# A change to a kernel

A Trainium2 kernel in raw Bass. Each change is traced through the code before it is run; then its result is given, and at the end why.

## The inputs

From the reference program:

~~~python
D_MODEL = 1024
BATCH = 1
SEQ = 512
DEPTH = 1
HEAD_DIM = 64
MOBA_HEADS = 8
MOBA_BLOCK = 256
MOBA_TOPK = 3
SWA_Q_HEADS = 8
SWA_KV_HEADS = 2
SWA_WINDOW = 128
N_REL_BUCKETS = 32
REL_MAX_DISTANCE = 2048
D_FF = 4 * D_MODEL
Q_CHUNK = 128
NORM_EPS = 1e-6
MOBA_WIDTH = MOBA_HEADS * HEAD_DIM
SWA_Q_WIDTH = SWA_Q_HEADS * HEAD_DIM
SWA_KV_WIDTH = SWA_KV_HEADS * HEAD_DIM
N_ATTN_HEADS = MOBA_HEADS + SWA_Q_HEADS
IN_WIDTH = 3 * MOBA_WIDTH + SWA_Q_WIDTH + 2 * SWA_KV_WIDTH + 2 * D_MODEL
kernel_name = "hybrid_moba_swa_gated_block"
_drawn_inputs = setup_inputs
def setup_inputs(seed: int = 0) -> dict:
    key = jax.random.key(seed)
    ks = jax.random.split(key, 20)
    f32 = jnp.float32
    nrm = lambda k, shape, s: jax.random.normal(k, shape, f32) * s
    return {
        "x": nrm(ks[0], (BATCH, SEQ, D_MODEL), 1.0),
        "rel_bias": nrm(ks[1], (N_REL_BUCKETS, N_ATTN_HEADS), 0.5),
        "g_mix": 1.0 + nrm(ks[2], (DEPTH, D_MODEL), 0.02),
        "w_in": nrm(ks[3], (DEPTH, D_MODEL, IN_WIDTH), D_MODEL ** -0.5),
        "b_gate": nrm(ks[4], (DEPTH, 2 * D_MODEL), 0.02),
        "q_norm_a": 1.0 + nrm(ks[5], (DEPTH, HEAD_DIM), 0.02),
        "k_norm_a": 1.0 + nrm(ks[6], (DEPTH, HEAD_DIM), 0.02),
        "q_norm_b": 1.0 + nrm(ks[7], (DEPTH, HEAD_DIM), 0.02),
        "k_norm_b": 1.0 + nrm(ks[8], (DEPTH, HEAD_DIM), 0.02),
        "sinks": nrm(ks[9], (DEPTH, SWA_Q_HEADS), 0.5),
        "w_branch_a": nrm(ks[10], (DEPTH, MOBA_WIDTH, D_MODEL), MOBA_WIDTH ** -0.5),
        "w_branch_b": nrm(ks[11], (DEPTH, SWA_Q_WIDTH, D_MODEL), SWA_Q_WIDTH ** -0.5),
        "w_out": nrm(ks[12], (DEPTH, D_MODEL, D_MODEL), D_MODEL ** -0.5),
        "g_ffn": 1.0 + nrm(ks[13], (DEPTH, D_MODEL), 0.02),
        "w_ff1": nrm(ks[14], (DEPTH, D_MODEL, D_FF), D_MODEL ** -0.5),
        "w_ff2": nrm(ks[15], (DEPTH, D_FF, D_MODEL), D_FF ** -0.5),
    }
def setup_inputs(seed=0):
    import zlib
    import numpy as np
    out = dict(_drawn_inputs(seed))
    spreads = {}
    factors = {'g_mix': 8.0,
     'b_gate': 8.0,
     'q_norm_a': 8.0,
     'k_norm_a': 8.0,
     'q_norm_b': 8.0,
     'k_norm_b': 8.0,
     'sinks': 29.841,
     'g_ffn': 8.669}
    for name, (base, spread) in spreads.items():
        noise = np.random.default_rng([zlib.crc32(name.encode()), seed]).standard_normal(out[name].shape)
        drawn = base * np.exp(spread * noise) if base else spread * noise
        out[name] = __import__('jax').numpy.asarray(drawn.astype(out[name].dtype))
    for name, factor in factors.items():
        out[name] = (out[name] * factor).astype(out[name].dtype)
    return out
~~~

## The kernel

This version passes the check below. Parts that the changes do not touch are left out, as marked.

~~~python
import numpy as np
import concourse.bass as bass
from concourse import mybir
from contextlib import ExitStack
D, S, HD, DFF = 1024, 512, 64, 4096
P = 128
KT = D // P
QT = S // P
NBUCKET, MAXDIST, WINDOW = 32, 2048, 128
EPS = 1e-6
MASK = -1e30
NH = 16
N_QKV, N_GATE, N_BRANCH, N_OUT = 18, 16, 8, 8
G_GATE = N_QKV
G_BRANCH = G_GATE + N_GATE
G_OUT = G_BRANCH + N_BRANCH
G_FF = G_OUT + N_OUT
CHUNKS, TILES = 8, 4
N_FF = CHUNKS * TILES
G_DOWN = G_FF + N_FF
N_SLABS = G_DOWN + N_FF
# ... lines 22 to 27 stand in the diff
QKV_KIND = ["va"] * N_VA + ["k", "q", "q", "q", "q"] + ["k", "q"] * 4 + ["v"]
QKV_TILE = [None] * N_VA + [0, 1, 2, 3, 4] + [5, 9, 6, 10, 7, 11, 8, 12] + [0]
FIRST_A = 9
Y_B, Y_A = 1, 9
C_MIX, C_FFN, C_BGATE, C_NORM, C_SINK, N_PAR = 0, 8, 16, 32, 36, 44
T_A, T_B, N_TAB = 0, 640, 1024
B11, B12, B21, B22 = range(4)
PRODUCTS = 7
X_BANK, Z_BANK, Y_BANK = 0, 2, 4
BANK_OF = [X_BANK, Z_BANK, Y_BANK, X_BANK, Z_BANK, Y_BANK, Z_BANK]
READ_LAST = [3, 6, 5, 0, 1, 2, 4]
OPENS = (0, 1, 2)
SUM_OF = [None, 1, 3, 0, 3, 1, 2]
SLOT = [0, 1, 2, 3, 0, 1, 2]
FREED_BY = [4, 5, 6, 3, 0, 1, 2]
# ... lines 43 to 47 left out
LAST_T_UNITS, LAST_B_UNITS = (1, 6), (0, 2, 3, 4, 5)
STEPS = 4 * NH // 2
def norm_column(slab):
    return C_NORM + (0 if slab < FIRST_A else 2) + (QKV_KIND[slab] == "q")
def build(nc, x_t, slabs, params, table, onehot, tab_dram, out):
    F32, R = mybir.dt.float32, mybir.dt.float32r
    ALU, ACT = mybir.AluOpType, mybir.ActivationFunctionType
    ctx = ExitStack()
    with ctx:
        def sb(name, shape, dt):
            return ctx.enter_context(nc.sbuf_tensor(name, shape, dt))
        def two(name, shape):
            at = nc.sbuf_base
            first = sb(name, shape, R)
            return first, nc.alloc_sbuf_tensor_at(name + "_again", shape, F32, offset=at)
# ... lines 63 to 69 stand in the diff
        qk_lo, qk_lo_again = two("qk_lo", [P, 13, S])
        v_parts = sb("v_parts", [P, 5, D], R)
        vb_parts = v_parts[:, 0, :].rearrange("p (r a d) -> p r a d", r=QT, a=4)
        va_parts = v_parts[:, 1:5, :].rearrange("p j n -> p (j n)").rearrange(
            "p (r t a d) -> p r t a d", r=QT, t=4, a=4)
        va_hi_part = [va_parts[:, r, :, :, :].rearrange("p t a d -> p (t a) d")[:, 0::2, :] for r in range(QT)]
        va_lo_part = [va_parts[:, r, :, :, :].rearrange("p t a d -> p (t a) d")[:, 1::2, :] for r in range(QT)]
        store = sb("store", [P, 16, S], F32)
        pt_hi = sb("pt_hi", [P, QT, S], R)
        pt_lo, pt_lo_again = two("pt_lo", [P, QT, S])
        y_both = sb("y_both", [P, S], F32)
        probs = sb("probs", [P, 4, S], F32)
        bias_m = sb("bias_m", [P, 4, S], F32)
        r_all = sb("r_all", [P, S], F32)
        ident = sb("ident", [P, P], F32)
        ones = sb("ones", [P, 1], F32)
        head_ones = pt_lo[:, 1, 0:P]
        par = sb("par", [P, N_PAR], F32)
        softmax = sb("softmax", [P, 3, 8], F32)
# ... lines 89 to 120 left out
        slab_2, slab_3 = (G_FF + 2) % WS, (G_FF + 3) % WS
        last_from = unit_from[:6] + [raw_b[B11]]
        last_hi = [unit_hi[0], w_hi[:, slab_2, :], w_hi[:, slab_3, :], unit_hi[3], unit_hi[1], unit_hi[2], unit_hi[0]]
        last_lo = [unit_lo[0], w_lo[:, slab_2, :], w_lo[:, slab_3, :], unit_lo[3], unit_lo[1], unit_lo[2], unit_lo[0]]
        def w_slot(k, c):
            return last_hi[k] if isinstance(c, int) and c == CHUNKS - 1 and k in (1, 2) else None
        def unit_at(k, c):
            if isinstance(c, int) and c == CHUNKS - 1:
# ... lines 129 to 135 left out
        a11, a12, a21, a22 = u_block(0, 0), u_block(1, 0), u_block(0, 1), u_block(1, 1)
        s_2, s_3 = halves(x_lo_again[:, 7, :]), halves(x_hi_again[:, 7, :])
        s_4 = halves(y_both[:, :])
        u_from = [a11, s_2, a21, a12, s_3, s_4, a22]
        sums = [[store[:, 8 + 2 * (m + 2 * (j // 2)) + j % 2, :] for m in range(2)] for j in range(4)]
        common = [pt_lo_again[:, 2 + m, :] for m in range(2)]
        x1_rows = store[:, 8:16, :].rearrange("p (t a) n -> p t (a n)", a=2)
        ms2, r2 = softmax[:, 0, 0:QT], softmax[:, 1, 0:QT]
        arrived = [sem(f"slab_arrived{i}") for i in range(RAW)]
        x_arrived = [sem(f"x_arrived{i}") for i in range(KT)]
        par_arrived = sem("par_arrived")
        tab_arrived = sem("tab_arrived")
        tab_stored = sem("tab_stored")
        bias_arrived = [sem(f"bias_arrived{i}") for i in range(4)]
        out_stored = sem("out_stored")
# ... lines 151 to 156 stand in the diff
        xsq_ready, xsum_ready = sem("xsq_ready"), sem("xsum_ready")
        va_hi_ready, va_lo_ready = sem("va_hi_ready"), sem("va_lo_ready")
        r_col_ready = sem("r_col_ready")
        xsum_hi_ready, xsum_lo_ready = sem("xsum_hi_ready"), sem("xsum_lo_ready")
        first_arrived = [sem("first_arrived0"), sem("first_arrived1")]
        first_ready = sem("first_ready")
        rest_ready = sem("rest_ready")
        ms_done, ms_ready, r_root_ready, r_ready = (sem(n) for n in ("ms_done", "ms_ready", "r_root_ready", "r_ready"))
        tab_done, tab_copied = sem("tab_done"), sem("tab_copied")
        hot_ready, tabw_hi_ready, tabw_lo_ready = sem("hot_ready"), sem("tabw_hi_ready"), sem("tabw_lo_ready")
        pre_ready, pre_v_ready = sem("pre_ready"), sem("pre_v_ready")
        sq_ready, ss_done, ss_read = sem("sq_ready"), sem("ss_done"), sem("ss_read")
        sq_lo_ready = sem("sq_lo_ready")
        root_ready, fix_ready = sem("root_ready"), sem("fix_ready")
# ... lines 171 to 176 left out
        pv_done, y_part_ready, y_sum_ready = sem("pv_done"), sem("y_part_ready"), sem("y_sum_ready")
        y_hi_ready, y_lo_ready = sem("y_hi_ready"), sem("y_lo_ready")
        gate_ready = sem("gate_ready")
        part_ready, m_ready = sem("part_ready"), sem("m_ready")
        m_hi_ready, m_lo_ready = sem("m_hi_ready"), sem("m_lo_ready")
        x2_arrived = [sem(f"x2_arrived{i}") for i in range(KT)]
        x1_hi_ready, x1_lo_ready = sem("x1_hi_ready"), sem("x1_lo_ready")
        x1t_done, x1_rows_ready = sem("x1t_done"), sem("x1_rows_ready")
        ms2_ready, r2_ready = sem("ms2_ready"), sem("r2_ready")
        relu_ready, u_ready, s_ready = sem("relu_ready"), sem("u_ready"), sem("s_ready")
        u_hi_ready, u_lo_ready = sem("u_hi_ready"), sem("u_lo_ready")
        b_arrived = [sem(f"b_arrived{i}") for i in range(4)]
        t_ready, t_lo_ready, b_lo_ready = sem("t_ready"), sem("t_lo_ready"), sem("b_lo_ready")
        unit_hi_ready = sem("unit_hi_ready")
# ... lines 191 to 196 stand in the diff
            return sum(kind == "v" for kind in QKV_KIND[:slab])
        def read(g):
            return g - N_QKV + 1
        def acc(g):
            return bank[(0, 1, 2, 6, 7)[g % 5]]
        def is_v(g):
            return QKV_KIND[g] == "v"
        N_QK, N_V = qk_count(N_QKV), v_count(N_QKV)
        LAST_Q, LAST_V = N_QKV - 2, N_QKV - 1
        def ss_bank(n):
            return bank[3 + n % 2] if n < N_QK - 1 else acc(LAST_Q - 2)
        def va_tile(r):
            return acc(r)[:, :].rearrange("p (h d) -> p h d", h=2 * N_VA)
        def key_tiles(i, qt):
# ... lines 211 to 262 left out
        def unit_count(k, c):
            order = LAST_UNITS if isinstance(c, int) and c == CHUNKS - 1 else range(PRODUCTS)
# ... lines 265 to 269 left out
        def freed_count(k, c):
            by = (LAST_FREED_BY if isinstance(c, int) and c == CHUNKS - 1 else FREED_BY)[k]
# ... lines 272 to 274 left out
        def tokens(j, m):
            return m + 2 * (j // 2)
        HALVES = [slice(0, S // 2), slice(S // 2, S)]
        def factor(j, m):
            t = tokens(j, m)
            return r2[:, t:t + 1]
        def load_first(engine, g):
            engine.dma_start(w_raw[:, g, 0:FIRST * P], slabs[g][:, 0:FIRST * P]).then_inc(first_arrived[g], 16)
        def load_rest(engine, g):
            engine.dma_start(w_raw[:, g, FIRST * P:D], slabs[g][:, FIRST * P:D]).then_inc(arrived[g], 16)
        block = ctx.enter_context(nc.Block())
        @block.sync
        def _(sp):
            def load_slab(g):
                if g >= RAW:
# ... lines 290 to 295 stand in the diff
            def load_bias(i):
                if i >= 4:
                    sp.wait_ge(max_ready, 8 * (i // 2 - 1))
                else:
                    sp.wait_ge(tab_stored, 16)
                at, n = (T_B, 2 * P) if i < 8 else (T_A, S)
                src = bass.AP(tensor=tab_dram.tensor, offset=i * N_TAB + at, ap=[[1, P], [1, n]])
                sp.dma_start(bias_m[:, i % 4, 0:n], src).then_inc(bias_arrived[i % 4], 16)
            sp.dma_start(par[:, :], params).then_inc(par_arrived, 16)
            for k in range(KT):
                if k == 4:
                    load_first(sp, 1)
                    load_rest(sp, 1)
                sp.dma_start(store[:, k, :], x_t[k]).then_inc(x_arrived[k], 16)
            sp.dma_start(hot, onehot).then_inc(tab_arrived, 16)
            sp.dma_start(tabw[0:NBUCKET, :], table).then_inc(tab_arrived, 16)
            def load_down(b, src):
                sp.dma_start(raw_b[b], src).then_inc(b_arrived[b], 16)
            def slab_of(c, g):
                if isinstance(c, int):
                    return slabs[c * TILES + g]
                at = sp.snap(c * TILES + g)
                return slabs[bass.ds(at, 1)].rearrange("a p n -> (a p) n")
            for g in range(2, G_FF + AHEAD):
                if g == 16:
                    sp.wait_ge(tab_copied, 2)
                    sp.dma_start(tab_dram, tab).then_inc(tab_stored, 16)
                if g == 17:
                    for i in range(4):
                        load_bias(i)
                if g >= G_GATE + 7 and (g - G_GATE - 3) % 2 == 0 and g - G_GATE - 3 < NH:
                    load_bias(g - G_GATE - 3)
                    load_bias(g - G_GATE - 2)
                if G_BRANCH + 6 <= g < G_OUT + 6:
                    n = g - G_BRANCH - 6
                    sp.wait_ge(acc_read, read(G_BRANCH + n))
                    sp.dma_start(store[:, n, :], x_t[n]).then_inc(x2_arrived[n], 16)
                if G_OUT + 5 <= g < G_OUT + 9:
                    if g == G_OUT + 5:
                        sp.wait_ge(max_ready, 2 * STEPS)
                        sp.wait_ge(slab_done, G_OUT)
                    b = (B11, B12, B22, B21)[g - G_OUT - 5]
                    load_down(b, slabs[G_DOWN + b])
# ... lines 339 to 345 stand in the diff
                sp.wait_ge(done, count)
                load_down(b, src)
            def loads(c, ups):
                for j in ups:
                    load_up(j, c)
                reload(B11, product_done, product_count(2, 1, c), c)
                reload(B12, product_done, product_count(4, 1, c), c)
                reload(B22, b_lo_ready, c * 3 + 3, c)
                reload(B21, t_lo_ready, c * 4 + 4, c)
            with sp.Fori(0, CHUNKS - 2) as c:
                loads(c, range(AHEAD, AHEAD + TILES))
            loads(CHUNKS - 2, [AHEAD])
            def store_part(count, j, m, part):
                sp.wait_ge(out_ready, count)
                at = slice(S * (j % 2) + part.start, S * (j % 2) + part.stop)
                sp.dma_start(out[tokens(j, m)][:, at], sums[j][m][:, part]).then_inc(out_stored, 16)
# ... lines 362 to 365 left out
            sp.wait_ge(out_stored, 16 * 9)
        @block.gpsimd
        def _(pool):
# ... lines 369 to 373 left out
            pool.wait_ge(w_hi_ready, 1)
            pool.tensor_scalar(w_hi[:, 0, FIRST * P:D], w_raw[:, 0, FIRST * P:D], 1.0, 0.0,
                               ALU.mult, ALU.add).then_inc(w_hi_ready, 1)
            def split_lo(g, count):
                pool.wait_ge(w_hi_ready, count)
                pool.tensor_tensor(w_lo[:, g % WS, :], w_raw[:, g % RAW, :],
                                   w_hi[:, g % WS, :].bitcast(F32), ALU.subtract).then_inc(w_lo_ready, 1)
            def qk_split_lo(g):
                t, n = QKV_TILE[g], qk_count(g)
                pool.wait_ge(qk_hi_ready, n + 1)
                pool.tensor_tensor(qk_lo[:, t, :], pre[n % 2], qk_hi[:, t, :].bitcast(F32),
                                   ALU.subtract).then_inc(qk_lo_ready, 1)
# ... lines 386 to 391 left out
            def y_lo(p):
                pool.wait_ge(y_hi_ready, p + 1)
                pool.tensor_tensor(qk_lo[:, y_tile(p), :], y_both[:, :], qk_hi[:, y_tile(p), :].bitcast(F32),
                                   ALU.subtract).then_inc(y_lo_ready, 1)
            pool.wait_ge(w_lo_ready, 3)
            for s in range(4, G_GATE + 2):
                split_lo(s, s + 3)
                if s - 4 >= N_VA:
                    qk_split_lo(s - 4)
            for step in range(STEPS + 1):
                if step >= 1:
                    normalise(step - 1)
                if step == 4:
                    qk_split_lo(LAST_Q)
                if step >= 3 and step % 2:
                    s = G_GATE + 2 + (step - 3) // 2
                    split_lo(s, s + 3)
                if step >= 8 and step % 4 == 0:
# ... lines 410 to 419 stand in the diff
                pool.tensor_tensor(low, from_, high.bitcast(F32), ALU.subtract).then_inc(b_lo_ready, 1)
            def chunk_lows(c):
                down_lo(0, c)
                up_lo(3, c)
                up_lo(4, c)
                down_lo(3, c)
                up_lo(5, c)
                up_lo(6, c)
                down_lo(5, c)
            def last_lows(c):
                down_lo(0, c)
                up_lo(3, c)
                pool.wait_ge(s_ready, c * 4 + 4)
                down_lo(2, c)
                pool.wait_ge(u_lo_ready, u_count(2, c))
                down_lo(3, c)
                down_lo(4, c)
                pool.wait_ge(u_lo_ready, u_count(3, c))
                down_lo(5, c)
            with pool.Fori(0, CHUNKS - 1) as c:
                chunk_lows(c)
            last_lows(CHUNKS - 1)
        @block.scalar
        def _(act):
            def split_hi(g, c=0):
                act.wait_ge(arrived[g % RAW], 16 * (g // RAW + 1) + c * (16 * TILES // RAW))
                if g >= WS:
                    act.wait_ge(slab_done, c * TILES + (g - WS + 1))
                act.activation(w_hi[:, g % WS, :], w_raw[:, g % RAW, :], ACT.Copy).then_inc(w_hi_ready, 1)
            def hi_part(g, part, loaded):
                act.wait_ge(loaded, 16)
                act.activation(w_hi[:, g, part], w_raw[:, g, part], ACT.Copy).then_inc(w_hi_ready, 1)
            load_first(act, 0)
            act.preload_act_table_set("natural_log_exp_and_others")
            load_rest(act, 0)
            act.wait_ge(par_arrived, 16)
            for k in range(KT):
                if k == 0:
                    hi_part(0, slice(0, FIRST * P), first_arrived[0])
                if k == 4:
                    act.wait_ge(w_hi_ready, 2)
                    hi_part(1, slice(0, FIRST * P), first_arrived[1])
                    hi_part(1, slice(FIRST * P, D), arrived[1])
                act.wait_ge(x_arrived[k], 16)
                act.activation(x_hi[:, k, :], store[:, k, :], ACT.Copy,
                               scale=par[:, C_MIX + k:C_MIX + k + 1]).then_inc(x_hi_ready, 1)
# ... lines 466 to 477 left out
            def power(out_, square, in_, ready, count):
                act.activation(out_, in_, ACT.Ln).then_inc(ready, 1)
                act.wait_ge(ready, count - 2)
                act.activation(out_, out_, ACT.Exp, scale=-0.5).then_inc(ready, 1)
                act.wait_ge(ready, count - 1)
                act.activation(square, out_, ACT.Square).then_inc(ready, 1)
            def qkv_hi(g):
# ... lines 485 to 488 left out
                act.activation(qk_hi[:, t, :], pre[n % 2], ACT.Copy).then_inc(qk_hi_ready, 1)
            def v_hi(g):
                act.wait_ge(vt_done, v_count(g) + 1)
                act.activation(vb_parts[:, :, 0::2, :],
                               bank[5][:, :].rearrange("p (t e d) -> p t e d", t=QT, e=2),
                               ACT.Copy).then_inc(v_hi_ready, 1)
# ... lines 495 to 500 left out
            def va_hi(r):
                act.wait_ge(slab_done, N_VA)
                act.wait_ge(r_col_ready, QT)
                act.activation(va_hi_part[r], va_tile(r), ACT.Copy,
                               scale=r_col[:, r:r + 1]).then_inc(va_hi_ready, 1)
# ... lines 506 to 512 left out
            def table_hi():
                act.wait_ge(tab_arrived, 32)
                act.wait_ge(const_ready, 3)
                act.activation(tabw_hi, tabw, ACT.Copy).then_inc(tabw_hi_ready, 1)
                for h in range(2):
                    act.activation(hot_r[h], hot[:, S * h:S * h + S], ACT.Copy).then_inc(hot_ready, 1)
# ... lines 519 to 528 left out
            def exps(step):
                for u, i, e, qt in units(step):
                    n = P * key_tiles(i, qt)[1]
                    if i < 8:
                        if u >= 4:
                            act.wait_ge(pt_done, u - 3)
                        act.activation(probs[:, u % 4, n:n + 1], par[:, C_SINK + i:C_SINK + i + 1],
                                       ACT.Copy).then_inc(sink_ready, 1)
# ... lines 537 to 539 left out
                    act.activation(probs[:, u % 4, 0:n], probs[:, u % 4, 0:n], ACT.Exp, scale=-1.0,
                                   bias=neg[:, u % 8:u % 8 + 1],
                                   accum_out=den[:, u % 8:u % 8 + 1]).then_inc(exp_ready, 1)
            def probs_t_hi(step):
                for u, i, e, qt in units(step):
                    keys = key_columns(i, qt)
                    act.wait_ge(pt_done, u + 1)
                    act.activation(pt_hi[:, slot(u), keys], bank[5 + e][:, keys], ACT.Copy).then_inc(pt_hi_ready, 1)
# ... lines 548 to 552 left out
            def y_parts(p):
                for i in (2 * p, 2 * p + 1):
# ... lines 555 to 557 left out
                    act.activation(y_part(i), y_bank(i % 2)[HD:P, :], ACT.Copy).then_inc(y_part_ready, 1)
            def y_hi(p):
                act.wait_ge(y_sum_ready, 2 * p + 2)
                act.activation(qk_hi[:, y_tile(p), :], y_both[:, :], ACT.Copy).then_inc(y_hi_ready, 1)
# ... lines 562 to 584 left out
            for n in range(N_BRANCH):
# ... lines 586 to 589 left out
                act.activation(x_hi[:, n, :], tmp_a, ACT.Copy).then_inc(m_hi_ready, 1)
            def x1_rows_copy(n):
                act.wait_ge(x1t_done, n + 1)
                act.activation(x1_rows[:, :, P * n:P * n + P], bank[n % 5][:, :].rearrange("p (t n) -> p t n", t=QT),
                               ACT.Copy).then_inc(x1_rows_ready, 1)
            for n in range(N_OUT):
                split_hi(G_OUT + n + 2)
                act.wait_ge(acc_read, read(G_OUT + n))
                act.activation(qk_hi[:, n, :], store[:, n, :], ACT.Copy,
                               scale=par[:, C_FFN + n:C_FFN + n + 1]).then_inc(x1_hi_ready, 1)
                if n:
                    x1_rows_copy(n - 1)
            def relu(j, c):
                act.wait_ge(slab_done, c * TILES + (G_FF + j + 1))
                act.activation(u_raw[:, j % TILES, :], bank[7 - j % 2][:, :], ACT.Relu).then_inc(relu_ready, 1)
            def square(j, c):
                act.wait_ge(relu_ready, c * TILES + (j + 1))
                u = u_raw[:, j % TILES, :]
                act.activation(u, u, ACT.Square).then_inc(u_ready, 1)
            def down_hi(k, c):
                from_, high, _ = unit_at(k, c)
                if k in T_UNITS:
                    act.wait_ge(t_ready, c * 4 + {1: 2, 2: 1, 4: 3, 6: 4}[k])
                else:
                    act.wait_ge(b_arrived[{0: B11, 3: B21, 5: B22}[k]], c * 16 + 16)
                if high is w_slot(k, c):
                    act.wait_ge(slab_done, c * TILES + (G_FF + k + 2))
                else:
                    act.wait_ge(product_done, freed_count(k, c))
                act.activation(high, from_, ACT.Copy).then_inc(unit_hi_ready, 1)
            def u_part_hi(k, c):
                if k in (1, 2, 4, 5):
                    act.wait_ge(s_ready, c * 4 + {4: 1, 2: 2, 1: 3, 5: 4}[k])
# ... lines 623 to 628 stand in the diff
            def chunk(c, first=False):
                down_hi(0, c)
                down_hi(1, c)
# ... lines 632 to 637 stand in the diff
                    mean_squares(0)
                    mean_squares(1)
# ... lines 640 to 645 stand in the diff
                if first:
                    mean_squares(2)
                    mean_squares(3)
                relu(3, c)
                square(3, c)
# ... lines 651 to 657 stand in the diff
                square(4, c)
                down_hi(5, c)
                down_hi(6, c)
            def last_chunk(c):
# ... lines 662 to 667 stand in the diff
                square(2, c)
                u_part_hi(0, c)
                down_hi(1, c)
                u_part_hi(4, c)
                relu(3, c)
                square(3, c)
                down_hi(2, c)
                for k in (1, 2, 3):
                    u_part_hi(k, c)
                down_hi(4, c)
                u_part_hi(5, c)
                down_hi(5, c)
                u_part_hi(6, c)
                down_hi(6, c)
            relu(0, 0)
            split_hi(G_FF + 2)
            square(0, 0)
            x1_rows_copy(KT - 1)
            chunk(0, first=True)
            with act.Fori(1, CHUNKS - 1) as c:
                chunk(c)
            last_chunk(CHUNKS - 1)
        @block.vector
        def _(dve):
            dve.memset(ones[:, :], 1.0 / D).then_inc(const_ready, 1)
# ... lines 693 to 696 left out
            dve.memset(mean_ones.bitcast(F32), 1.0 / D)
# ... lines 698 to 705 left out
            def split_first(g):
                part = slice(0, FIRST * P)
                dve.wait_ge(w_hi_ready, 2 * g + 1)
                dve.tensor_tensor(w_lo[:, g, part], w_raw[:, g, part], w_hi[:, g, part].bitcast(F32),
                                  ALU.subtract).then_inc(first_ready, 1)
            def split_rest(g):
                part = slice(FIRST * P, D)
                dve.wait_ge(w_hi_ready, 2 * g + 2)
                dve.tensor_tensor(w_lo[:, g, part], w_raw[:, g, part], w_hi[:, g, part].bitcast(F32),
                                  ALU.subtract).then_inc(rest_ready, 1)
            for k in range(KT):
# ... lines 717 to 724 left out
                dve.scalar_tensor_tensor(out=x_lo[:, k, :], in0=store[:, k, :],
                                         scalar=par[:, C_MIX + k:C_MIX + k + 1],
                                         in1=x_hi[:, k, :].bitcast(F32), op0=ALU.mult,
                                         op1=ALU.subtract).then_inc(x_lo_ready, 1)
            def split_lo(g, lots):
                dve.wait_ge(w_hi_ready, g + 3)
                dve.tensor_tensor(w_lo[:, g % WS, :], w_raw[:, g % RAW, :],
                                  w_hi[:, g % WS, :].bitcast(F32), ALU.subtract).then_inc(w_lo_ready, lots)
            split_lo(2, 2)
            for k in range(1, KT):
                if k == KT - 2:
                    split_lo(3, 1)
# ... lines 737 to 739 left out
                if k == KT - 1:
                    dve.tensor_tensor(x_sum_hi, x_sum, xsq[k % 4], ALU.add).then_inc(xsum_hi_ready, 1)
                dve.tensor_tensor(x_sum, x_sum, xsq[k % 4], ALU.add).then_inc(xsum_ready, 1)
            dve.wait_ge(xsum_hi_ready, 1)
            dve.wait_ge(xsum_ready, KT - 1)
            dve.tensor_tensor(x_sum_lo, x_sum, x_sum_hi.bitcast(F32), ALU.subtract).then_inc(xsum_lo_ready, 1)
            def refine(out_, root_, square, x, ready, count):
# ... lines 747 to 749 left out
                dve.scalar_tensor_tensor(out=out_, in0=out_, scalar=1.5, in1=root_, op0=ALU.add,
                                         op1=ALU.mult).then_inc(ready, 1)
            def qk_split_squares(g):
# ... lines 753 to 756 left out
                dve.tensor_tensor(sq_lo[n % 2], sq[n % 2], sq_hi[n % 2].bitcast(F32),
                                  ALU.subtract).then_inc(sq_lo_ready, 1)
            def x_mean_square():
                dve.wait_ge(ms_done, 1)
                dve.tensor_scalar(r_inv_sq, bank[5][:, :], EPS, None, ALU.add).then_inc(ms_ready, 1)
# ... lines 762 to 766 left out
                for r in range(QT):
                    if r:
                        dve.wait_ge(r_col_ready, r)
                    dve.tensor_tensor_reduce(out=diagonal, in0=r_all[:, P * r:P * r + P], in1=ident[:, :], scale=1.0,
                                             scalar=0.0, op0=ALU.mult, op1=ALU.add,
                                             accum_out=r_col[:, r:r + 1]).then_inc(r_col_ready, 1)
            def va_lo(r):
                dve.wait_ge(va_hi_ready, r + 1)
                dve.scalar_tensor_tensor(out=va_lo_part[r], in0=va_tile(r), scalar=r_col[:, r:r + 1],
                                         in1=va_hi_part[r].bitcast(F32), op0=ALU.mult,
                                         op1=ALU.subtract).then_inc(va_lo_ready, 1)
            def qk_mean(g):
# ... lines 779 to 782 left out
                dve.scalar_tensor_tensor(out=mean_sq[n % 2], in0=r_inv_sq, scalar=EPS, in1=ss_bank(n)[:, :],
                                         op0=ALU.mult, op1=ALU.add).then_inc(ss_read, 1)
# ... lines 785 to 805 left out
            def v_split_lo(g):
                t = QKV_TILE[g]
                dve.wait_ge(v_hi_ready, v_count(g) + 1)
                dve.tensor_tensor(vb_parts[:, :, 1::2, :],
                                  bank[5][:, :].rearrange("p (t e d) -> p t e d", t=QT, e=2),
                                  vb_parts[:, :, 0::2, :].bitcast(F32),
                                  ALU.subtract).then_inc(v_lo_ready, 1)
# ... lines 813 to 818 left out
            for g in range(N_VA, N_QKV):
                if g in (10, 11):
                    table_half(g - 10)
                if g == 8:
                    dve.wait_ge(tabw_hi_ready, 1)
                    dve.tensor_tensor(tabw_lo, tabw, tabw_hi.bitcast(F32), ALU.subtract).then_inc(tabw_lo_ready, 1)
# ... lines 825 to 832 left out
            def scores_max(u, i, e, qt):
# ... lines 834 to 840 left out
                dve.tensor_tensor_reduce(
                    out=probs[:, u % 4, 0:n], in0=scores_at(step, e), in1=bias_m[:, i % 4, bias_columns(i, n)],
                    scale=-1.0, scalar=par[:, C_SINK + i:C_SINK + i + 1] if i < 8 else 3e38,
                    op0=ALU.add, op1=ALU.min, accum_out=neg[:, u % 8:u % 8 + 1]).then_inc(max_ready, 1)
# ... lines 845 to 848 left out
            def probs_t_lo(u, i, e, qt):
                keys = key_columns(i, qt)
                dve.wait_ge(pt_hi_ready, u + 1)
                dve.tensor_tensor(pt_lo[:, slot(u), keys], bank[5 + e][:, keys], pt_hi[:, slot(u), keys].bitcast(F32),
                                  ALU.subtract).then_inc(pt_lo_ready, 1)
# ... lines 854 to 857 left out
            def y_sums(p):
                for i in (2 * p, 2 * p + 1):
# ... lines 860 to 862 left out
                    dve.tensor_tensor(y_both[HEADS[i % 2], ::-1], y_bank(i % 2)[0:HD, :], y_part(i),
                                      ALU.add).then_inc(y_sum_ready, 1)
            def y_lo(p):
                dve.wait_ge(y_hi_ready, p + 1)
                dve.tensor_tensor(qk_lo[:, y_tile(p), :], y_both[:, :], qk_hi[:, y_tile(p), :].bitcast(F32),
                                  ALU.subtract).then_inc(y_lo_ready, 1)
# ... lines 869 to 887 left out
            for n in range(N_BRANCH):
# ... lines 889 to 897 left out
                if g + 2 == LATE:
                    dve.wait_ge(w_hi_ready, LATE + 3)
                    dve.wait_ge(w_lo_ready, LATE - 1)
                    dve.tensor_tensor(w_lo[:, LATE % WS, :], w_raw[:, LATE % RAW, :],
                                      w_hi[:, LATE % WS, :].bitcast(F32), ALU.subtract).then_inc(w_lo_ready, 1)
                dve.wait_ge(part_ready, n + 1)
                dve.wait_ge(acc_read, read(g))
                dve.tensor_tensor(tmp_a, tmp_a, tmp_b, ALU.add).then_inc(m_ready, 1)
                dve.wait_ge(m_hi_ready, n + 1)
                dve.tensor_tensor(x_lo[:, n, :], tmp_a, x_hi[:, n, :].bitcast(F32),
                                  ALU.subtract).then_inc(m_lo_ready, 1)
            for n in range(N_OUT):
# ... lines 910 to 912 left out
                dve.tensor_tensor(store[:, n, :], bank[5 + n % 2][:, :], store[:, n, :],
                                  ALU.add).then_inc(acc_read, 1)
                dve.wait_ge(x1_hi_ready, n + 1)
                dve.scalar_tensor_tensor(out=qk_lo[:, n, :], in0=store[:, n, :],
                                         scalar=par[:, C_FFN + n:C_FFN + n + 1],
                                         in1=qk_hi[:, n, :].bitcast(F32), op0=ALU.mult,
                                         op1=ALU.subtract).then_inc(x1_lo_ready, 1)
            def weight_sum_1(c):
                dve.wait_ge(b_arrived[B11], c * 16 + 16)
                dve.wait_ge(b_arrived[B12], c * 16 + 16)
                dve.tensor_tensor(t_1, raw_b[B12], raw_b[B11], ALU.subtract).then_inc(t_ready, 1)
            def weight_sum_2(c):
                dve.wait_ge(b_arrived[B22], c * 16 + 16)
                dve.wait_ge(t_ready, c * 4 + 1)
                dve.tensor_tensor(t_2, raw_b[B22], t_1, ALU.subtract).then_inc(t_ready, 1)
            def weight_sum_3(c):
                dve.tensor_tensor(raw_b[B12], raw_b[B22], raw_b[B12], ALU.subtract).then_inc(t_ready, 1)
            def weight_sum_4(c):
                dve.wait_ge(b_arrived[B21], c * 16 + 16)
                dve.tensor_tensor(t_2, raw_b[B21], t_2, ALU.subtract).then_inc(t_ready, 1)
# ... lines 933 to 939 left out
            def down_lo(k, c):
                from_, high, low = unit_at(k, c)
                dve.wait_ge(unit_hi_ready, unit_count(k, c))
                dve.tensor_tensor(low, from_, high.bitcast(F32), ALU.subtract).then_inc(t_lo_ready, 1)
            def u_part_lo(k, c):
                dve.wait_ge(u_hi_ready, u_count(k, c))
                dve.tensor_tensor(halves(x_lo[:, k, :]), u_from[k], halves(x_hi[:, k, :]).bitcast(F32),
                                  ALU.subtract).then_inc(u_lo_ready, 1)
            def u_sums_even(c):
                dve.wait_ge(u_ready, c * TILES + 3)
                dve.tensor_tensor(s_3, a11, a21, ALU.subtract).then_inc(s_ready, 1)
                u_part_lo(0, c)
                u_part_lo(4, c)
            def u_sums_odd(c):
                dve.wait_ge(u_ready, c * TILES + 4)
                dve.tensor_tensor(a21, a21, a22, ALU.add).then_inc(s_ready, 1)
                dve.wait_ge(s_ready, c * 4 + 2)
                dve.tensor_tensor(s_2, a21, a11, ALU.subtract).then_inc(s_ready, 1)
                dve.wait_ge(s_ready, c * 4 + 3)
                dve.tensor_tensor(s_4, a12, s_2, ALU.subtract).then_inc(s_ready, 1)
# ... lines 960 to 963 left out
            def scaled(j, m, product, ready):
                to = sums[j][m]
                dve.scalar_tensor_tensor(out=to, in0=product, scalar=factor(j, m), in1=to,
                                         op0=ALU.mult, op1=ALU.add).then_inc(ready, 1)
            def add_product(k, m, c):
# ... lines 969 to 972 left out
                if k == 0:
                    dve.tensor_tensor(common[m], out_, common[m], ALU.add).then_inc(sum_read, 1)
# ... lines 975 to 989 left out
            dve.tensor_scalar(r2, ms2, 1.0 / D, EPS, ALU.mult, ALU.add).then_inc(r2_ready, 1)
# ... lines 991 to 994 left out
            with dve.Fori(1, CHUNKS - 2) as c:
# ... lines 996 to 999 left out
            b, c = CHUNKS - 2, CHUNKS - 1
# ... lines 1001 to 1016 left out
            dve.tensor_tensor(last_from[6], raw_b[B21], t_2, ALU.subtract).then_inc(t_ready, 1)
# ... lines 1018 to 1048 left out
            dve.scalar_tensor_tensor(out=to[:, part], in0=bank[Z_BANK + 1][:, part], scalar=factor(2, 1),
                                     in1=to[:, part], op0=ALU.mult, op1=ALU.add).then_inc(rest_sum_ready, 1)
# ... lines 1051 to 1055 left out
            for h, part in enumerate(HALVES):
# ... lines 1057 to 1061 left out
                dve.scalar_tensor_tensor(out=to[:, part], in0=product[:, part], scalar=factor(2, 1), in1=to[:, part],
                                         op0=ALU.mult, op1=ALU.add).then_inc(out_ready, 1)
        @block.tensor
        def _(pe):
# ... lines 1066 to 1073 left out
            def weight(g, kt):
                c = slice(P * kt, P * kt + P)
                return w_hi[:, g % WS, c], w_lo[:, g % WS, c]
# ... lines 1077 to 1103 left out
            def qkv_read(g):
                if g < N_VA:
                    pe.wait_ge(va_lo_ready, g + 1)
                elif is_v(g):
# ... lines 1108 to 1132 left out
            def va_weight(kt):
                g, at = kt // 2, slice(S * (kt % 2), S * (kt % 2) + S)
                return w_hi[:, g % WS, at], w_lo[:, g % WS, at]
            def va_product(kt, r, n):
# ... lines 1137 to 1139 left out
                elif n == 1:
                    if kt % 2 == 0 and kt < 4:
                        pe.wait_ge(first_ready, kt // 2 + 1)
                    elif kt < 4:
# ... lines 1144 to 1149 left out
            for kt in range(KT):
                if kt < 4:
                    pe.wait_ge(w_hi_ready, kt + 1)
                else:
                    pe.wait_ge(w_lo_ready, kt // 2)
# ... lines 1155 to 1166 left out
            for g in range(N_VA, N_QKV):
                pe.wait_ge(w_lo_ready, g)
# ... lines 1169 to 1226 left out
            def gate_part(j, kts, stop):
                g = G_GATE + j
                if kts[0] == 0:
                    pe.wait_ge(w_lo_ready, g)
# ... lines 1231 to 1258 left out
            def branch_b(n, kts=(0, 1, 2, 3)):
                g = G_BRANCH + n
                if kts[0] == 0:
                    pe.wait_ge(w_lo_ready, g)
                    if n == 0:
                        pe.wait_ge(acc_read, read(g - 1))
                    elif n == 1:
# ... lines 1266 to 1290 left out
            def out_part(n, kts):
                g = G_OUT + n
                if kts[0] == 0:
                    pe.wait_ge(w_lo_ready, g)
# ... lines 1295 to 1303 left out
                pe.wait_ge(acc_read, read(G_OUT + n))
                if n >= 5:
                    pe.wait_ge(x1_rows_ready, n - 4)
                for t in range(QT):
                    last = pe.transpose(bank[n % 5][:, P * t:P * t + P], store[:, n, P * t:P * t + P], ident[:, :])
                    if (n, t) == (N_OUT - 2, 0):
                        last.then_inc(product_done, 2 * PRODUCTS)
                last.then_inc(x1t_done, 1)
            out_part(0, range(KT - 1))
            out_part(1, [0, 1])
            out_part(0, [KT - 1])
            out_part(1, range(2, KT))
            x1_transpose(0)
            for n in range(2, N_OUT):
                out_part(n, range(KT))
# ... lines 1319 to 1325 stand in the diff
            def product_part(k, m, out_, high, low, cols, opens):
                to = out_[:, cols]
                for p in range(2):
                    at = slice(S // 2 * p + P * m, S // 2 * p + P * m + P)
                    u_high, u_low = x_hi[:, k, at], x_lo[:, k, at]
                    pe.matmul(to, u_high, high[:, p, cols], start=(opens and p == 0), stop=False,
                              skip_group_check=True)
                    pe.matmul(to, u_high, low[:, p, cols], start=False, stop=False, skip_group_check=True)
                    last = pe.matmul(to, u_low, high[:, p, cols], start=False, stop=(p == 1), skip_group_check=True)
                return last
            def product(k, c, final=False):
                by_dve, by_pool = (LAST_T_UNITS, LAST_B_UNITS) if final else (T_UNITS, B_UNITS)
                if k in by_dve:
                    pe.wait_ge(t_lo_ready, c * len(T_UNITS) + (by_dve.index(k) + 1))
                else:
# ... lines 1341 to 1345 left out
                for m in range(2):
                    back = READ_LAST[k]
                    if final and k == 6:
                        pe.wait_ge(out_ready, 3 + m)
                    else:
                        pe.wait_ge(sum_read, product_count(back, m, c) - (2 * PRODUCTS if back >= k else 0))
                    out_ = bank[BANK_OF[k] + m]
                    if final and (k, m) == (6, 1):
                        product_part(k, m, out_, high, low, HALVES[0], False).then_inc(half_done, 1)
                        product_part(k, m, bank[LAST_HALF], high, low, HALVES[1], True).then_inc(product_done, 1)
                    else:
                        product_part(k, m, out_, high, low, slice(0, S), k in OPENS).then_inc(product_done, 1)
            pe.wait_ge(w_lo_ready, G_FF)
            for kt in range(KT):
                pe.wait_ge(x1_lo_ready, kt + 1)
                last = slab_part(G_FF, bank[7], from_qk, [kt], kt == 0, kt == KT - 1)
            last.then_inc(slab_done, 1)
            x1_transpose(N_OUT - 1)
            with pe.Fori(0, CHUNKS - 2) as c:
                for j in range(1, TILES + 1):
                    up(j, c)
                for k in range(PRODUCTS):
                    product(k, c)
            b, c = CHUNKS - 2, CHUNKS - 1
            for j in range(1, TILES + 1):
                up(j, b)
            for k in range(5):
                product(k, b)
            for j in range(1, TILES):
                up(j, c)
            for k in (5, 6):
                product(k, b)
            for k in range(PRODUCTS):
                product(k, c, True)
def rel_bucket(n):
    n = np.maximum(n, 0)
    exact = NBUCKET // 2
    nf = np.maximum(n, 1).astype(np.float32)
    large = exact + (np.log(nf / np.float32(exact)) / np.float32(np.log(MAXDIST / exact))
                     * np.float32(NBUCKET - exact)).astype(np.int32)
    return np.where(n < exact, n, np.minimum(large, NBUCKET - 1))
# ... lines 1387 to 1393 left out
def as_slabs(w):
    n = w.shape[1] // P
    return w.reshape(KT, P, n, P).transpose(2, 1, 0, 3).reshape(n, P, D)
def kernel(**inputs):
# ... lines 1398 to 1403 left out
    at = np.cumsum([0, wa, wa, wa, wa, 2 * HD, 2 * HD, D])
    qa, ka, va, qb, kb, vb, ga, gb = (w_in[:, i:j] for i, j in zip(at, [*at[1:], w_in.shape[1]]))
    qb = qb.reshape(D, 8, HD)[:, order_b].reshape(D, wa)
    ka, qa = ka.reshape(D, 4, P), qa.reshape(D, 4, P)
    kq = [t[:, p] for p in range(4) for t in (ka, qa)]
    va_slabs = va.reshape(KT // 2, 2, P, S).transpose(0, 2, 1, 3).reshape(KT // 2, P, D)
    w_qkv = np.concatenate([kb, qb, *kq, vb, ga, gb], axis=1)
    branch_b = a["w_branch_b"][0].reshape(8, HD, D)[order_b].reshape(wa, D)
    w_branch = np.concatenate([branch_b, a["w_branch_a"][0]], axis=0)
    half = D // 2
    down = a["w_ff2"][0].reshape(CHUNKS, 2, 2, P, 2, half).transpose(0, 2, 4, 3, 1, 5).reshape(N_FF, P, D)
# ... lines 1415 to 1425 left out
    arrays = {
        "x_t": a["x"].reshape(S, D).T.reshape(KT, P, S),
# ... lines 1428 to 1434 left out
    out = nc.dram_tensor("out", (QT, P, D), F32, kind="ExternalOutput").ap()
    build(nc, *aps, tab_dram, out)
    r = run_bass_kernel_spmd(nc, [arrays], core_ids=[0])
    return r.results[0]["out"].reshape(1, S, D)
~~~

## The check

Each version is built for the chip and then run in the instruction-level simulator with its race detector on. The run must end, and the outputs must be finite and agree with the reference within bounds. A version can fail by a data race, a semaphore race, a deadlock, NaN or inf, wrong values, a read of memory that it has not written, or a refusal by the build. The simulator fills memory that was never written with NaN and refuses most reads of bytes that still belong to an earlier tile.

## Change 1, to the kernel above

~~~diff
--- before.py
+++ after.py
@@ -22,6 +22,7 @@
 LATE = G_BRANCH + 2
 AHEAD = 7
 RAW, WS = 4, 2
+CHUNK_SLOTS = TILES // WS
 FIRST = 4
 WARM_UP = 10
 N_VA = 4
@@ -63,7 +64,8 @@
         def sem(name):
             return ctx.enter_context(nc.semaphore(name))
         w_raw = sb("w_raw", [P, RAW, D], F32)
-        w_hi, w_lo = sb("w_hi", [P, WS, D], R), sb("w_lo", [P, WS, D], R)
+        w_hi = sb("w_hi", [P, WS, D], R)
+        w_lo, w_lo_again = two("w_lo", [P, WS, D])
         x_hi, x_hi_again = two("x_hi", [P, KT, S])
         x_lo, x_lo_again = two("x_lo", [P, KT, S])
         qk_hi, qk_hi_again = two("qk_hi", [P, 13, S])
@@ -151,6 +153,8 @@
         const_ready, ident_ready = sem("const_ready"), sem("ident_ready")
         par_ready = sem("par_ready")
         w_hi_ready, w_lo_ready = sem("w_hi_ready"), sem("w_lo_ready")
+        w_minus_ready = sem("w_minus_ready")
+        w_lo_added = [sem(f"w_lo_added{i}") for i in range(WS)]
         slab_done = sem("slab_done")
         acc_read = sem("acc_read")
         x_hi_ready, x_lo_ready = sem("x_hi_ready"), sem("x_lo_ready")
@@ -191,6 +195,8 @@
         product_done, sum_read = sem("product_done"), sem("sum_read")
         rest_sum_ready, half_done = sem("rest_sum_ready"), sem("half_done")
         out_ready = sem("out_ready")
+        def lo_added(j, c):
+            return 16 * (CHUNK_SLOTS * c + (j - 1) // WS + 1)
         def qk_count(slab):
             return sum(kind in "qk" for kind in QKV_KIND[:slab])
         def v_count(slab):
@@ -290,6 +296,8 @@
                     if g < RAW + 2:
                         sp.wait_ge(first_ready, g - RAW + 1)
                         sp.wait_ge(rest_ready, g - RAW + 1)
+                    elif g - RAW > G_FF:
+                        sp.wait_ge(w_lo_added[(g - RAW) % WS], lo_added(g - RAW - G_FF, 0))
                     else:
                         sp.wait_ge(w_lo_ready, g - RAW)
                 sp.dma_start(w_raw[:, g % RAW, :], slabs[g]).then_inc(arrived[g % RAW], 16)
@@ -339,7 +347,7 @@
                 load_slab(g)
             def load_up(j, c):
                 src = slab_of(c, G_FF + j)
-                sp.wait_ge(w_lo_ready, c * TILES + (G_FF + j - RAW))
+                sp.wait_ge(w_lo_added[(G_FF + j - RAW) % WS], lo_added(j - RAW, c))
                 sp.dma_start(w_raw[:, (G_FF + j) % RAW, :], src).then_inc(arrived[(G_FF + j) % RAW], 16)
             def reload(b, done, count, c):
                 src = slab_of(c, G_DOWN + TILES + b)
@@ -410,10 +418,17 @@
                     y_lo(step // 4 - 2)
             split_lo(G_BRANCH + 1, G_BRANCH + 4)
             split_lo(LATE + 1, LATE + 4)
-            for g in range(LATE + 2, G_FF + 3):
+            for g in range(LATE + 2, G_FF + 1):
                 split_lo(g, g + 3)
+            for g in (G_FF + 1, G_FF + 2):
+                pool.wait_ge(w_hi_ready, g + 3)
+                pool.tensor_tensor(w_lo[:, g % WS, :], w_raw[:, g % RAW, :],
+                                   w_hi[:, g % WS, :].bitcast(F32), ALU.subtract).then_inc(w_lo_added[g % WS], 16)
             def up_lo(j, c):
-                split_lo(G_FF + j, c * TILES + (G_FF + j + 3))
+                g = G_FF + j
+                pool.wait_ge(w_minus_ready, c * TILES + (j - 2))
+                pool.dma_start(w_lo_again[:, g % WS, :], w_raw[:, g % RAW, :],
+                               accum_op=ALU.add).then_inc(w_lo_added[g % WS], 16)
             def down_lo(k, c):
                 from_, high, low = unit_at(k, c)
                 pool.wait_ge(unit_hi_ready, unit_count(k, c))
@@ -623,6 +638,10 @@
                 else:
                     act.wait_ge(u_ready, c * TILES + (3 if k == 0 else 4))
                 act.activation(halves(x_hi[:, k, :]), u_from[k], ACT.Copy).then_inc(u_hi_ready, 1)
+            def split_minus(j, c):
+                g = G_FF + j
+                act.activation(w_lo[:, g % WS, :], w_raw[:, g % RAW, :], ACT.Copy,
+                               scale=-1.0).then_inc(w_minus_ready, 1)
             def mean_squares(t):
                 act.activation(flat(store[:, 2 * t:2 * t + 2, :]), x1_rows[:, t, :], ACT.Square,
                                accum_out=ms2[:, t:t + 1]).then_inc(ms2_ready, 1)
@@ -632,6 +651,7 @@
                 down_hi(2, c)
                 relu(1, c)
                 split_hi(G_FF + 3, c)
+                split_minus(3, c)
                 square(1, c)
                 if first:
                     act.wait_ge(x1_rows_ready, KT)
@@ -640,6 +660,7 @@
                 down_hi(3, c)
                 relu(2, c)
                 split_hi(G_FF + 4, c)
+                split_minus(4, c)
                 square(2, c)
                 u_part_hi(0, c)
                 u_part_hi(4, c)
@@ -651,7 +672,9 @@
                 for k in U_ORDER[2:]:
                     u_part_hi(k, c)
                 split_hi(G_FF + 5, c)
+                split_minus(5, c)
                 split_hi(G_FF + 6, c)
+                split_minus(6, c)
                 down_hi(4, c)
                 act.wait_ge(u_lo_ready, c * PRODUCTS + PRODUCTS)
                 relu(4, c)
@@ -662,6 +685,7 @@
                 down_hi(0, c)
                 relu(1, c)
                 split_hi(G_FF + 3, c)
+                split_minus(3, c)
                 square(1, c)
                 down_hi(3, c)
                 relu(2, c)
@@ -1319,7 +1343,7 @@
                 x1_transpose(n - 1)
             def up(j, c):
                 g = G_FF + j
-                pe.wait_ge(w_lo_ready, c * TILES + g)
+                pe.wait_ge(w_lo_added[g % WS], lo_added(j, c))
                 if j >= 2:
                     pe.wait_ge(relu_ready, c * TILES + (j - 1))
                 slab_part(g, bank[7 - j % 2], from_qk, range(KT)).then_inc(slab_done, 1)
~~~

### Trace

1. The diff, hunk by hunk.
- Constants: `CHUNK_SLOTS = TILES // WS` = 2.
- Allocation: `w_lo` becomes a `two(...)` pair, an R tensor with an F32 view `w_lo_again` at the same address.
- Semaphores: `w_minus_ready` and `w_lo_added[0..1]`.
- Helper: `lo_added(j, c)`.
- SP `load_slab`: for g - RAW > G_FF it waits on `w_lo_added`. `load_up` does the same.
- Pool: slabs G_FF+1 and G_FF+2 now increment `w_lo_added` by 16. `up_lo` becomes an accumulating DMA from `w_raw` into `w_lo_again`.
- ACT: `split_minus` is defined, then called for 3, 4, 5, 6 in `chunk` and for 3 in `last_chunk`.
- PE `up`: waits on `w_lo_added`.

2. Allocation. `two` takes `at = nc.sbuf_base`, allocates [P, 2, 1024] R (8192 bytes per partition), and places the F32 view at the same offset. The order is still `w_hi`, then `w_lo`, so no byte is added. Both names cover the same 4-byte elements, so slot s of one is slot s of the other.

3. Arithmetic. Is `w_lo` the same value? Before, it was w_raw - w_hi. Now ACT writes Copy(-1.0 * w_raw) into an R output. `split_hi` writes Copy(w_raw) into R. Negation changes only the sign, so a sign-symmetric rounding gives exactly -w_hi. The DMA adds w_raw, giving w_raw - w_hi. The F32 destination is not rounded to R, but the residue only holds the bits that `w_hi` dropped, so any difference is far below the result's precision. The values hold.

4. Legality of the DMA. The Trainium skill's page on DMA bandwidth and descriptors restricts accumulate and cast to SWDGE. This one is issued from `pool`. Source and destination are both F32 in SBUF, [128, 1024], so there is no cast. The partition is dim 0 on each side, rows are contiguous and every element is named once. 128 partitions give k = 16.

5. Base indices. G_FF = 18+16+8+8 = 50, RAW = 4, WS = 2. Slab 50+j has low slot j % 2. `lo_added(j, c)` = 16*(2c + (j-1)//2 + 1). At c = 0: j=1 gives 16 (slot 1), j=2 gives 16 (slot 0), j=3 gives 32 (slot 1), j=4 gives 32 (slot 0), j=5 gives 48, j=6 gives 48. At c = 1, j=1 and j=2 give 48, which match j=5 and j=6 of c = 0.

6. Producers of those counts. Pool's `tensor_tensor` for 51 takes slot 1 to 16 and that for 52 takes slot 0 to 16. `chunk_lows(0)` issues j=3 (slot 1: 32), j=4 (slot 0: 32), j=5 (slot 1: 48), j=6 (slot 0: 48). Middle trip c = 3: j=3 gives 16*(6+2) = 128; its predecessors on slot 1 are 16 plus six DMAs = 112, so 128 is right. After c = 6 each slot has 16 + 14*16 = 240. `last_lows(7)` adds slot 1: 256. PE `up(3, 7)` waits 16*(14+2) = 256, and `up(1, 7)` and `up(2, 7)` wait 240. All are met.

7. `w_minus_ready`. Each `chunk` adds four, in order 3, 4, 5, 6. `up_lo(j, c)` waits 4c + j - 2: 1, 2, 3, 4 at c = 0; 13 for j=3 at c = 3; 29 for (3, 7), where 28 + 1 increments exist. Pool keeps the order 3, 4, 5, 6. Only ACT increments it.

8. `w_lo_ready` now stops at slab 50. The convention is count g after slab g (`split_lo(2, 2)` makes 2), so it ends at 50. PE waits `w_lo_ready, G_FF` = 50 before slab 50. SP: g = 54 has g-RAW = 50 and waits 50; g = 55 has 51 and takes `w_lo_added[1]` >= 16; g = 56 has 52 and takes `w_lo_added[0]` >= 16. No printed wait asks for more than 50.

9. Does ACT overwrite `w_lo` while PE still reads it? `split_minus(3, 0)` writes slot 1, last read by slab 51. The preceding `split_hi(53)` waits `slab_done >= 52`, which slab 51 raises. For j=6 the wait is `slab_done >= 55`, raised by slab 54, the prior reader of slot 0. Slab 54 in turn waited for its own low DMA. So both earlier readers and writers are finished.

10. Is the DMA ordered after ACT's write? The increment is attached to the activation and Pool waits on it before issuing. That page warns that nothing holds destination bytes between an accumulate's read and its write. Until the completion count nobody touches the slot: PE waits for it, and ACT's next write of the slot lies behind PE's `slab_done`.

11. Does a reload overwrite `w_raw` while the DMA or ACT reads it? `load_up(7, 0)` fills raw slot 57 % 4 = 1, held by slab 53. It waits `w_lo_added[1] >= lo_added(3, 0)` = 32, the full completion of slab 53's DMA, which follows `split_hi` and `split_minus`. `load_up(10, c)` waits `lo_added(6, c)` on slot 0. The final `load_up(7, 6)` waits 16*(12+2) = 224 for j=3 of chunk 6. Closed by those waits.

12. Can two DMAs fill one count together? The skill warns of two in flight on a shared semaphore. The next DMA on slot s needs `split_minus` two slabs later, which needs `slab_done` of the current slab, and PE raised that only after the current full count. One is in flight per slot; increments before the DMAs come from Pool computes that PE has also waited for.

13. A compute increment of 16 precedes DMA increments on one semaphore. The skill says to dedicate a DMA semaphore and have it 0 at first DMA use; here it is 16. The count is a multiple of 16 and ordered before the first DMA, so no wait is ambiguous. Whether a builder check refuses the mixture is not shown; it remains the main risk.

14. The last chunk reuses `w_lo` as unit storage. `down_hi(1, 7)` waits `slab_done` at 28+53, which is slab 52 of that chunk done; low slot 0 is written after `unit_hi_ready`. `down_hi(2, 7)` waits 28+54, after `up(3, 7)`, whose low came by the 256 count. Slot 1 is then free of the DMA.

15. Deadlock. `split_minus` adds no wait, and it stands right after the `split_hi` that formerly released Pool. Pool does not stall on completion, so its later `down_lo` moves no later in dependency. SP and PE wait on DMAs that depend only on ACT and Pool steps already ahead of them. No cycle appears. `CHUNK_SLOTS * c` puts an int to the left of the loop value; the value is the intended one.

16. Forecast. The riskiest new access is the accumulate into `w_lo_again`. It is closed before by `w_minus_ready` and `split_hi`'s `slab_done` wait, and after by PE's `w_lo_added` wait. Counts agree on first, middle and last trips. What remains is the mixed use of `w_lo_added`, so a pass is expected with some doubt about the build.

Verdict before the run: it passes the check (chance of passing: 74 in 100).

### Result

The version read memory that it had not written, or went out of bounds.

~~~text
RuntimeError: Attempt to read data for sbuf tensor w_lo_again_49 (id: 9) accessed memory that's potentially conflicting with
  - w_lo (line 59, 
~~~

## Trying a fix

The message refuses a read through `w_lo_again_49` (id 9) of bytes held by `w_lo`. Its line 59 is the `return` in `sb`, which allocated `w_lo`; the text is cut there. `split_minus` writes -w_hi through `w_lo`, then `up_lo`'s `accum_op=ALU.add` must read its destination, and the change names that destination `w_lo_again`. Two allocations over one address do not share written contents. The first such read is for slab 53, slot 1. Writing the negative through the F32 alias would lose the rounding to R and leave zero. The repair must keep the rounded write, the accumulate and PE's read in one tensor: a bitcast destination does so, and the alias allocation goes.

~~~diff
--- before.py
+++ after.py
@@ -65,6 +65,5 @@
             return ctx.enter_context(nc.semaphore(name))
         w_raw = sb("w_raw", [P, RAW, D], F32)
-        w_hi = sb("w_hi", [P, WS, D], R)
-        w_lo, w_lo_again = two("w_lo", [P, WS, D])
+        w_hi, w_lo = sb("w_hi", [P, WS, D], R), sb("w_lo", [P, WS, D], R)
         x_hi, x_hi_again = two("x_hi", [P, KT, S])
         x_lo, x_lo_again = two("x_lo", [P, KT, S])
@@ -428,5 +427,5 @@
                 g = G_FF + j
                 pool.wait_ge(w_minus_ready, c * TILES + (j - 2))
-                pool.dma_start(w_lo_again[:, g % WS, :], w_raw[:, g % RAW, :],
+                pool.dma_start(w_lo[:, g % WS, :].bitcast(F32), w_raw[:, g % RAW, :],
                                accum_op=ALU.add).then_inc(w_lo_added[g % WS], 16)
             def down_lo(k, c):
~~~

ACT writes `w_lo`, the DMA reads and writes `w_lo` as F32, and PE reads `w_lo`, so no name changes over the bytes. Both DMA sides remain F32, the space total is the same, and no count moves. The new risk is a build rule that an R matmul operand must come from an R write: the DMA's F32 write is now visible on that tensor. `mean_ones.bitcast(F32)` is a precedent, though only for a memset. The mixed increments on `w_lo_added` also remain untested. Chance of passing: 66 in 100.

The patched version stopped with an error in the simulator.

~~~text
RuntimeError: Attempt to update semaphore #127 w_lo_added1 in software dma but it must start at 0 and instead its value is 16
~~~

### A second try, on top of the first

The first cause holds: the refused read is gone, and the fault it hid now shows, the one step 13 left open. Semaphore #127, `w_lo_added1`, must be 0 when its first software DMA uses it and is 16. Slab 51 (`G_FF + 1`, slot 1) was split by a Pool `tensor_tensor` that adds 16 to it, before `up_lo` issues slab 53's DMA. Slab 52 does the same to `w_lo_added0`. The two compute increments have to leave: slabs 51 and 52 go back to `w_lo_ready`, which reaches 52, as do SP's waits for them. `lo_added` loses its + 1, so (1, 0) is 0, (3, 0) is 16, (3, 3) is 112 and (3, 7) is 240. In `up`, j = 1 and 2 also wait for `w_lo_ready`, since a count of 0 guards nothing.

~~~diff
--- before.py
+++ after.py
@@ -196,5 +196,5 @@
         out_ready = sem("out_ready")
         def lo_added(j, c):
-            return 16 * (CHUNK_SLOTS * c + (j - 1) // WS + 1)
+            return 16 * (CHUNK_SLOTS * c + (j - 1) // WS)
         def qk_count(slab):
             return sum(kind in "qk" for kind in QKV_KIND[:slab])
@@ -296,6 +296,4 @@
                         sp.wait_ge(first_ready, g - RAW + 1)
                         sp.wait_ge(rest_ready, g - RAW + 1)
-                    elif g - RAW > G_FF:
-                        sp.wait_ge(w_lo_added[(g - RAW) % WS], lo_added(g - RAW - G_FF, 0))
                     else:
                         sp.wait_ge(w_lo_ready, g - RAW)
@@ -418,10 +416,6 @@
             split_lo(G_BRANCH + 1, G_BRANCH + 4)
             split_lo(LATE + 1, LATE + 4)
-            for g in range(LATE + 2, G_FF + 1):
+            for g in range(LATE + 2, G_FF + 3):
                 split_lo(g, g + 3)
-            for g in (G_FF + 1, G_FF + 2):
-                pool.wait_ge(w_hi_ready, g + 3)
-                pool.tensor_tensor(w_lo[:, g % WS, :], w_raw[:, g % RAW, :],
-                                   w_hi[:, g % WS, :].bitcast(F32), ALU.subtract).then_inc(w_lo_added[g % WS], 16)
             def up_lo(j, c):
                 g = G_FF + j
@@ -1343,4 +1337,6 @@
             def up(j, c):
                 g = G_FF + j
+                if j <= WS:
+                    pe.wait_ge(w_lo_ready, G_FF + j)
                 pe.wait_ge(w_lo_added[g % WS], lo_added(j, c))
                 if j >= 2:
~~~

Both `w_lo_added` semaphores now start at 0 and receive only DMA increments of 16. Slot 1 ends chunk 6 at 224, which `up(1, 7)` awaits, and chunk 7 adds 16 for `up(3, 7)`. `load_up(7, 6)` waits for 208, the thirteenth DMA on slot 1. The zero waits at (1, 0) and (2, 0) precede the first DMAs through `slab_done`. What stays untried is the race detector's view of the accumulate and the values after the first DMA. Chance of passing: 80 in 100.

The patched version passed the check.

The run confirms the two tries together: one tensor name for the low slots, and `w_lo_added` raised by DMAs alone. The patched version was not run on a chip. The bitcast only quiets the check, since the addresses and the data stay the same; the later patch cures the semaphore's start. The first try's sentence that two allocations over one address do not share written contents says too much: the message shows a refused read of bytes held under another name, not that the bytes differ. The accumulate is kept. The added `w_lo_ready` wait in `up` was not tested alone; after the first trip it is already met.

## Why change 1 failed

Two rules decide the case. The stated check refuses most reads through one tensor of bytes that still belong to another, even where both are placed at the same address. An accumulating DMA does read its destination (Trainium skill, DMA bandwidth and descriptors). Before the change, in the printed lines, Pool and DVE wrote `w_lo` and PE read it, all by that one name.

The second rule is that a DMA's semaphore must be 0 at its first DMA use, as the same page says. The simulator enforces it for a software DMA, and a multiple of 16 does not satisfy it. Before the change the low parts of these slabs were counted on `w_lo_ready`, which only compute instructions raise in the printed lines.

On a chip both names are the same address, and `w_minus_ready` orders write before read. The refusal of the name is therefore checker only, and the bitcast satisfies the ownership check rather than mending data flow. The failing version on a chip is not run.

The trace in hindsight. Step 2 stated "Both names cover the same 4-byte elements, so slot s of one is slot s of the other". That is true of the addresses, but the step stopped there and did not ask whether a read through the second name is allowed.

The needed question was who writes `w_lo_again` before its first read. Step 10 examined exactly this pair and cited the destination read, but asked only about order. Step 16 went wrong: it named this access as the riskiest, called it closed by semaphores, which cannot change ownership, and left only the mixed use of `w_lo_added` open.

The slot and semaphore counts in steps 5 to 8 and 11 recount correctly for the failing version.

Step 13 quoted the rule that the second fault breaks and saw that the value was 16. It then argued that a multiple of 16 leaves no wait ambiguous, which is not what the rule asks, and left the refusal as a risk of the build. The first try's run showed it to be a refusal in the simulator. In the patched version the two slabs split before the first DMA raise `w_lo_ready` again, and `lo_added` counts DMAs only.

To carry over. When a change gives a buffer a second tensor name at the same address, match each read, including an accumulating DMA's read of its destination, with the name under which those bytes were last written. Ordering by semaphores does not settle that check, whereas a `bitcast` of the one tensor passed here. See also that a software DMA's semaphore is 0 at its first DMA use: a compute increment still standing on it breaks the rule, even when it is a multiple of 16.
